# A change to a kernel

A Trainium2 kernel in raw Bass. Each change is traced through the code before it is run; then its result is given, and at the end why.

## The inputs

From the reference program:

~~~python
D_MODEL = 1024
BATCH = 1
SEQ = 512
DEPTH = 1
N_GROUPS = 4
GROUP_WIDTH = D_MODEL // N_GROUPS
HEAD_DIM = 64
GROUP_HEADS = GROUP_WIDTH // HEAD_DIM
CONV_CH = GROUP_WIDTH
CONV_WIDTH = 3
NSA_HEADS = GROUP_HEADS
CMP_LEN = 32
CMP_STRIDE = 16
SLC_LEN = 64
N_SLC = 16
WINDOW = 512
CMP_HIDDEN = GROUP_WIDTH
MLA_HEADS = GROUP_HEADS
Q_LORA = 3 * GROUP_WIDTH // 4
KV_LORA = GROUP_WIDTH // 2
NOPE_DIM = HEAD_DIM
ROPE_DIM = HEAD_DIM // 2
V_DIM = HEAD_DIM
ROPE_THETA = 10000.0
SB_HEADS = GROUP_HEADS
N_BUCKETS = 32
MAX_DISTANCE = 128
D_FF = 4 * D_MODEL
Q_BLOCK = 128
EPS = 1e-6
A_SIZES = [CONV_CH] * 3
NSA_SIZES = [NSA_HEADS * HEAD_DIM] + [HEAD_DIM] * 6 + [3 * NSA_HEADS]
MLA_SIZES = [Q_LORA, KV_LORA, ROPE_DIM]
SB_SIZES = [SB_HEADS * HEAD_DIM] * 3
IN_SIZES = A_SIZES + NSA_SIZES + MLA_SIZES + SB_SIZES
IN_COLS = sum(IN_SIZES)
f32 = jnp.float32
MEM_LEN = 256
HG_HEADS = 4
HG_KEY_DIM = 128
HG_VAL_DIM = 128
HG_KW = HG_HEADS * HG_KEY_DIM
HG_CHUNK = 64
def setup_inputs(seed=0):
    out = dict(first_inputs(seed))
    for name, value in second_inputs(seed + 1).items():
        if name != "x":
            out[name + "_2"] = value
    return out
def setup_inputs(seed=0):
    import zlib
    import numpy as np
    out = dict(_drawn_inputs(seed))
    spreads = {}
    factors = {'conv_b': 6.658,
     'nsa_q_norm': 8.0,
     'nsa_k_norm': 8.0,
     'mla_q_a_norm': 7.111,
     'mla_kv_norm': 5.164,
     'mla_q_norm': 7.855,
     'mla_k_norm': 7.165,
     'out_norm_w': 3.592,
     'norm2_w': 3.543,
     'norm_mix_2': 8.0,
     'lower_bounds_2': 8.0,
     'hg_norm_2': 8.0,
     'attn_sink_2': 8.0,
     'norm_mem_2': 8.0,
     'norm_mem_kv_2': 8.0,
     'norm_ffn_2': 20.468,
     'conv_b_2': 56.433,
     'final_norm_2': 8.039}
    for name, (base, spread) in spreads.items():
        noise = np.random.default_rng([zlib.crc32(name.encode()), seed]).standard_normal(out[name].shape)
        drawn = base * np.exp(spread * noise) if base else spread * noise
        out[name] = __import__('jax').numpy.asarray(drawn.astype(out[name].dtype))
    for name, factor in factors.items():
        out[name] = (out[name] * factor).astype(out[name].dtype)
    return out
~~~

## The kernel

This version passes the check below. Parts that the changes do not touch are left out, as marked.

~~~python
import math
from contextlib import ExitStack
import numpy as np
import concourse.bass as bass
from concourse import mybir
ALU = mybir.AluOpType
ACT = mybir.ActivationFunctionType
AX_X = mybir.AxisListType.X
F32 = mybir.dt.float32
F32R = mybir.dt.float32r
I32 = mybir.dt.int32
U32 = mybir.dt.uint32
P = 128
S = 512
D = 1024
TT = S // P
KT = D // P
EPS = 1e-6
MASKED = -1e30
NO_KEY = 1e28
SLOTS = 3
SLOT = 2048
PAIRS = 2
PART = 1024
# ... lines 25 to 32 left out
def make_consts():
    parts = {}
# ... lines 35 to 38 left out
    row, col = np.arange(P)[:, None], np.arange(P)[None, :]
# ... lines 40 to 74 left out
    at, where = 0, {}
# ... lines 76 to 92 left out
def two_blocks(nc, A, out):
    consts, where, _ = make_consts()
    ctx = ExitStack()
    with ctx:
        def sb(name, cols, dt=F32):
            return ctx.enter_context(nc.sbuf_tensor(name, [P, cols], dt))
        def sem(name):
            return ctx.enter_context(nc.semaphore(name))
        SHARED = where["suffix"][0]
# ... lines 102 to 107 left out
        for names in (b1_names, b2_names):
            at = SHARED
# ... lines 110 to 119 left out
        col_at, at = {}, 0
# ... lines 121 to 123 left out
        def col(name, i=0, rows=slice(0, P)):
            return col_sb[rows, col_at[name] + i:col_at[name] + i + 1]
        ring = sb("ring", SLOTS * SLOT)
        res = sb("res", KT * S)
        w_high = sb("w_high", PAIRS * PART, F32R)
        w_low = sb("w_low", PAIRS * PART, F32R)
        with nc.sbuf_tensor("mem_high", [P, KT * S], F32) as mem_high, \
                nc.sbuf_tensor("mem_low", [P, KT * S], F32) as mem_low:
            pass
        act_high = sb("act_high", KT * S, F32R)
        act_low = sb("act_low", KT * S, F32R)
        with nc.sbuf_tensor("below_rel", [P, 22 * S], F32), nc.sbuf_tensor("rel_parts", [P, 2 * S], F32R) as rel_parts, \
# ... lines 136 to 141 stand in the diff
        rb = sb("rb", 2 * S)
        with nc.sbuf_tensor("last_high", [P, PART], F32R) as last_high, \
                nc.sbuf_tensor("last_low", [P, PART], F32R) as last_low:
            pass
        in_rb = sb("in_rb", S)
        prob = sb("prob", 2 * S)
        prob_t = sb("prob_t", 2 * S)
        small = sb("small", 64)
        level_keys = sb("level_keys", S)
        def tile(buf, i, w=S):
            return buf[:, i * w:(i + 1) * w]
        def xt(k):
            return tile(res, k)
        def nt(k):
            return tile(act_high, k), tile(act_low, k)
        def ar(i, n=1):
            return arena[:, i * S:(i + n) * S]
        bank = [ctx.enter_context(nc.psum_tensor(f"bank{i}", [P, S], F32)) for i in range(8)]
# ... lines 160 to 176 left out
        hidden_used = sem("hidden_used")
        part_high = sem("part_high")
        part_out = sem("part_out")
        w_rounded = sem("w_rounded")
        w_split = sem("w_split")
# ... lines 182 to 187 left out
        taken_dve = sem("taken_dve")
# ... lines 189 to 191 left out
        big_rb = sem("big_rb")
# ... lines 193 to 232 left out
        sb_c = sem("sb_c")
        sb_l = sem("sb_l")
        sb_t = sem("sb_t")
# ... lines 236 to 241 stand in the diff
            ins.then_inc(own[who][1], 1)
            eng.wait_ge(own[who][1], own[who][0])
        def cut(w, r0, rows, c0, cols):
# ... lines 245 to 247 left out
        loads, load_at = [], {}
# ... lines 249 to 302 left out
        def slot(name):
            s = load_at[name] % SLOTS
            return ring[:, s * SLOT:(s + 1) * SLOT]
# ... lines 306 to 311 left out
        def part_list(i):
# ... lines 313 to 317 left out
            for cols, c0, src, *base in loads[i]:
                k, c = src.shape[1], src.shape[2]
                at = base[0] if base else 0
                found.append((dst[:, at:at + k * cols].rearrange("p (k c) -> p k c", c=cols)[:, :, c0:c0 + c], src))
            return found
        parts_of = [3 if x[0][0] == "wq" else len(x) for x in loads]
# ... lines 324 to 329 stand in the diff
        def use_banks(*banks):
            turn_of["banks"], turn_of["next"] = banks, 0
        def plan(name, who, load_name=None, ends=False, in_bank=None):
            if in_bank is None:
                in_bank = turn_of["banks"][turn_of["next"] % len(turn_of["banks"])]
                turn_of["next"] += 1
            bank_at[name] = in_bank
            tile_before[name] = tile_in.get(in_bank)
            tile_in[in_bank] = name
            tile_at[name] = len(tiles)
            tiles.append((name, who))
            if ends:
# ... lines 342 to 351 stand in the diff
            for i in range(2):
                plan(f"{kind}{h}{i}", "dve")
        plan("cq0", "dve", in_bank=4)
# ... lines 355 to 465 left out
            plan(f"mx{m}", "dve")
        for m in range(8):
# ... lines 468 to 478 stand in the diff
        split("ka", "p12", 0)
        split("va", "p12", P)
        for n, first in (("qr", 0), ("z", 2), ("v", 6), ("g", 8)):
            for h in range(8 if n == "z" else 4):
                split(f"{n}{h}", f"p{first + h // 2}", (h % 2) * P)
        for m in range(8):
            for n in ("ga", "gr"):
                split(f"{n}{m}", f"{n}{m // 2}", (m % 2) * P)
# ... lines 487 to 496 stand in the diff
        def taken(eng, name):
            n = tile_at[name]
            who = tiles[n][1]
            eng.wait_ge(taken_act if who == "act" else taken_dve, count(who, n + 1))
# ... lines 501 to 504 left out
        def filled(eng, name):
            eng.wait_ge(tile_filled, tile_at[name] + 1)
            return bank[bank_at[name]]
# ... lines 508 to 535 stand in the diff
                    else:
                        filled(eng, last)
                nc.scalar.activation(part(w_high, name), raw_part(name), ACT.Copy).then_inc(w_rounded, 1)
                next_part["act"] += 1
        PHASE_ENDS = ("s_v1", "wd31", "gr7", "we21")
        def ahead(eng, name):
            i = min(w_part_at[name] + PAIRS, *(w_part_at[e] for e in PHASE_ENDS if w_part_at[e] >= w_part_at[name]))\
                if name not in PHASE_ENDS else w_part_at[name]
            round_weights(eng, part_names[i])
        def low_ahead(eng, name):
            i = w_part_at[name]
            split_on_dve(eng, min(i + PAIRS, *(w_part_at[e] for e in PHASE_ENDS if w_part_at[e] >= i), len(w_parts) - 1))
        def split_on_dve(eng, upto):
# ... lines 549 to 554 stand in the diff
                nc.vector.tensor_tensor(part(w_low, name), raw_part(name), part(w_high, name).bitcast(F32),
                                        ALU.subtract).then_inc(w_split, 1)
                next_part["dve"] += 1
        def split_weights(eng, upto):
            while next_part["pool"] <= w_part_at[upto]:
                i = next_part["pool"]
                name = part_names[i]
                eng.wait_ge(w_rounded, i + 1)
                nc.gpsimd.tensor_tensor(part(w_low, name), raw_part(name), part(w_high, name).bitcast(F32),
                                        ALU.subtract).then_inc(w_split, 1)
                next_part["pool"] += 1
        AB, AV, AQ, KCVC, KSKW, KS2, KW2 = 0, 2, 4, 6, 7, 8, 9
        SZ = 10
# ... lines 568 to 636 left out
        def norm_sums(eng, name):
# ... lines 638 to 642 left out
            for i, a in enumerate(src):
                r0 = a.shape[0]
                at = (2 * (u % 2) + i) * S
# ... lines 646 to 668 left out
        bigs, big_at, split_big_at = [], {}, {}
# ... lines 670 to 694 left out
        def fin_sums(eng, src, first=False, last=False):
            if first:
                taken(eng, "d2n0")
            for t in range(TT):
                ins = nc.tensor.matmul(bank[bank_at["d2n0"]][:, t:t + 1], src[:, t * P:(t + 1) * P], ones[:, 0:1],
# ... lines 700 to 702 left out
        def fin_turn(eng, half, t, ks):
# ... lines 704 to 708 left out
            for k in ks:
                eng.wait_ge(fin_gained, 4 * half + k + 1)
                ins = nc.tensor.transpose(b[:, k * P:(k + 1) * P], ar(8 + 4 * half + k)[:, t * P:(t + 1) * P], ident)
            if KT // 2 - 1 in ks:
                ins.then_inc(fin_mm, 1)
        def fin_factor(eng):
            eng.wait_ge(fin_ss, 1)
            link(eng, "act", nc.scalar.activation(token_rb, bank[bank_at["d2n0"]][:, 0:TT], ACT.Ln, bias=eps_col,
                                                  scale=1.0 / D))
            nc.scalar.activation(token_rb, token_rb, ACT.Exp, scale=-0.5).then_inc(fin_rb, 1)
        acc = ctx.enter_context(nc.sbuf_tensor("acc", [P, S], F32))
# ... lines 720 to 737 left out
        def big_sum(eng, name):
            b = big_at[name]
            w = bigs[b][3]
            for k in range(8):
# ... lines 742 to 744 left out
                if k == 0:
                    if b > 1:
                        eng.wait_ge(big_ss, b - 1)
                    nc.gpsimd.tensor_copy(acc[:, 0:w], s_k).then_inc(big_add, 1)
                else:
                    eng.wait_ge(big_add, n)
                    nc.gpsimd.tensor_tensor(acc[:, 0:w], acc[:, 0:w], s_k, ALU.add).then_inc(big_add, 1)
        def big_total(eng, name):
            b = big_at[name]
            w = bigs[b][3]
            eng.wait_ge(big_add, 8 * b + 8)
            nc.tensor.matmul(bank[BIG_BANK][:, 0:w], ones, acc[:, 0:w], start=True, stop=True).then_inc(big_ss, 1)
        def big_factor(eng, name):
# ... lines 758 to 760 left out
            link(eng, "act", nc.scalar.activation(rb[:, 0:w], bank[BIG_BANK][:, 0:w], ACT.Ln, bias=eps_col,
                                                  scale=1.0 / D))
            nc.scalar.activation(rb[:, 0:w], rb[:, 0:w], ACT.Exp, scale=-0.5).then_inc(big_rb, 1)
        def big_apply(eng, name):
            b = big_at[name]
            src, dst, gain, w = bigs[b]
            eng.wait_ge(big_rb, b + 1)
# ... lines 768 to 773 left out
        def mix_high_again(eng, k):
            eng.wait_ge(mix_tmp, k + 1)
            nt_free(eng, "va", k)
            nc.scalar.activation(nt(k)[0], ar(12 + k), ACT.Copy).then_inc(mix_high, 1)
        def mix_low_again(eng, k):
            high, low = nt(k)
            eng.wait_ge(mix_high, k + 1)
            nc.vector.tensor_tensor(low, ar(12 + k), high.bitcast(F32), ALU.subtract).then_inc(mix_low, 1)
        def gained_high(eng, name, k, last_tile=None):
            src, _, gain, _ = bigs[big_at[name]]
            if last_tile:
                nt_free(eng, last_tile, k)
            nc.scalar.activation(nt(k)[0], src(k), ACT.Copy, scale=col(gain, k)).then_inc(big_high, 1)
        def gained_low(eng, name, k):
            src, _, gain, _ = bigs[big_at[name]]
            high, low = nt(k)
# ... lines 790 to 796 stand in the diff
            else:
                eng.wait_ge(nt_read, 7 * LAST_TILES.index(name) + k + 1)
        def big_ready(eng, name, k):
            eng.wait_ge(big_out, 8 * big_at[name] + k + 1)
# ... lines 801 to 817 left out
        def part_round(eng, name):
            src, (high, _) = splits[split_src_at[name]]
            nc.scalar.activation(high, src, ACT.Copy).then_inc(part_high, 1)
        def part_rest(eng, name):
            src, (high, low) = splits[split_src_at[name]]
            eng.wait_ge(part_high, split_src_at[name] + 1)
            nc.vector.tensor_tensor(low, src, high.bitcast(F32), ALU.subtract).then_inc(part_out, 1)
        def in_parts(eng, name):
            eng.wait_ge(part_out, split_src_at[name] + 1)
        def round_hidden(eng, name, parts, n, before, up, ready=None, then=None):
            for k in range(n):
                if k >= 8:
                    eng.wait_ge(hidden_used, before + k - 7)
                else:
                    nt_free(eng, f"{up}{n - 1}", k)
                if ready:
                    eng.wait_ge(ready, k + 1)
                else:
                    taken(eng, f"{up}{k}")
                part_round(eng, f"{name}{k}")
                if k == 3 and then:
                    then()
# ... lines 840 to 845 stand in the diff
                for qt in range(TT):
                    for kind in ("cmp", "slc", "win"):
                        units.append((kind, h, qt))
# ... lines 849 to 923 left out
        SCALE = {"cmp": 64 ** -0.5, "slc": 64 ** -0.5, "win": 64 ** -0.5, "mla": 96 ** -0.5, "gqa": 64 ** -0.5,
# ... lines 925 to 929 left out
        def shift(eng, u):
            kind, h, qt = units[u]
            scale, w = SCALE[kind], width(u)
# ... lines 933 to 941 left out
            if kind in ("slc", "win"):
                add = strips[:, h * S + (TT - 1 - qt) * P:(h + 1) * S]
# ... lines 944 to 1042 left out
        def attend_pe(eng, u0, u1, ahead_by=3, between=None):
# ... lines 1044 to 1054 left out
        def attend_act(eng, u0, u1, pair_end, between=None):
# ... lines 1056 to 1068 left out
        def attend_dve_early(eng, u0, u1, between=None):
# ... lines 1070 to 1081 left out
        def attend_dve(eng, u0, u1, between=None):
# ... lines 1083 to 1099 left out
        ST_AT = [0, 512, 896, 1152]
# ... lines 1101 to 1166 left out
        QH, FG, VR, GR, QA = 0, 4, 12, 16, 20
# ... lines 1168 to 1176 left out
        low, one_low, low_e = cols2[:, 0:8], cols2[:, 8:16], cols2[:, 16:32]
# ... lines 1178 to 1180 left out
        padded = [ar(22, 3)[:, 520 * i:520 * i + S + 2] for i in range(2)]
        conv_c, conv_e = (ar(25), ar(26)), (ar(27), ar(28))
# ... lines 1183 to 1220 left out
        conv2_out = sem("conv2_out")
        conv2_silu = sem("conv2_silu")
# ... lines 1223 to 1501 left out
        by_tile("nffn", A["norm_ffn_2"][0])
        for j in range(3):
            rows_of("cw2", A["conv_w_2"][0, j].rearrange("(k p) -> k p", p=P), 22 * j)
        by_tile("cb2", A["conv_b_2"][0])
        by_tile("fin", A["final_norm_2"])
        gain_load = column_loads.pop(0)
        cw2 = cw2_sb[:, :].rearrange("p (a c) -> p a c", c=64)
# ... lines 1509 to 1540 left out
        def _(eng):
# ... lines 1542 to 1571 left out
            for k in range(8):
                eng.wait_ge(mem_sq, k // 2 + 1)
                a = acc[:, 0:256]
                ins = nc.gpsimd.tensor_tensor(a, a, mem_square(k), ALU.add) if k else \
# ... lines 1576 to 1578 left out
            ins.then_inc(mem_sum, 1)
# ... lines 1580 to 1591 left out
            eng.dma_start(pos_i.bitcast(I32), A["positions_2"].to_broadcast([P, S])).then_inc(pos_in, 16)
# ... lines 1593 to 1602 left out
            eng.dma_start(rb[:, :], A["consts"][:, c0:c0 + 2 * S]).then_inc(carry_in, 16)
# ... lines 1604 to 1612 left out
            eng.wait_ge(mem_k_stored, 16)
            eng.wait_ge(mem_v_stored, 64)
            eng.dma_start(ar(16, 4), mem_k_dram).then_inc(mem_back, 16)
# ... lines 1616 to 1621 stand in the diff
            def turn_input(k):
                eng.wait_ge(x_in[k // 4], 16)
                b = open_tile(eng, f"x{k}")
# ... lines 1625 to 1630 left out
            nc.tensor.transpose(bank[7][0:P, 0:KT], row_stage[0:KT, 0, :], ident[0:KT, 0:KT]).then_inc(cols_turned, 1)
            square_sum(eng, 0)
            square_sum(eng, 1)
# ... lines 1634 to 1640 stand in the diff
                    if big:
                        big_ready(eng, big, k)
                    if parts:
                        in_parts(eng, f"{parts}{k}")
                    if name == "qr0":
                        eng.wait_ge(mix_low, k + 1)
                    a_high, a_low = nt(k)
                    passes = ((high, a_high), (high, a_low), (low, a_high))
                    for n, (w, a) in enumerate(passes):
                        last = nc.tensor.matmul(b[0:rows, :], w[:, k, 0:rows], a, start=k == 0 and n == 0,
                                                stop=k == KT - 1 and n == 2)
                    if name in LAST_TILES and k < KT - 1:
                        last.then_inc(nt_read, 1)
                if KT - 1 in ks:
                    last.then_inc(tile_filled, 1)
# ... lines 1656 to 1671 left out
            def down(name, hidden_name, parts, n, between=None):
                banks = [open_tile(eng, f"{name}{m}") if m < 4 else bank[m] for m in range(KT)]
                def step(k, m):
                    (a_high, a_low), w = nt(k % 8), [part(x, f"{parts}{k}")[:, m, :] for x in (w_high, w_low)]
                    for p, (w_, a) in enumerate(((w[0], a_high), (w[0], a_low), (w[1], a_high))):
                        ins = nc.tensor.matmul(banks[m][:, :], w_, a, start=k == 0 and p == 0,
                                               stop=k == n - 1 and p == 2)
# ... lines 1679 to 1687 stand in the diff
                    step(n - 2, m)
                    step(n - 1, m).then_inc(tile_filled, 1)
                    if between:
# ... lines 1691 to 1958 left out
            def att_branch(m, k):
# ... lines 1960 to 1962 left out
                at = 256 * k + (m % 2) * P
                ins = nc.tensor.matmul(bank[bank_at[f"att{m}"]][:, :], slot(f"ba{m // 2}")[:, at:at + P], ar(QA + k),
# ... lines 1965 to 1982 left out
            def rec_branch(m, k):
# ... lines 1984 to 1987 left out
                at = 512 * k + (m % 4) * P
                ins = nc.tensor.matmul(bank[bank_at[f"rec{m}"]][:, :], slot(f"br{m // 4}")[:, at:at + P], ar(QH + k),
                                       start=k == 0, stop=k == 3)
                if k == 3:
                    ins.then_inc(tile_filled, 1)
# ... lines 1993 to 2004 left out
            for m in range(8):
                features(f"memq{m}", big="mem" if m == 0 else None)
                if m == 0:
                    big_total(eng, "mem")
            taken(eng, "memq7")
            eng.wait_ge(mem_back, 32)
            attend_pe(eng, N_GQA, N_ALL)
# ... lines 2012 to 2023 stand in the diff
                        fin_turn(eng, 0, t, range(4))
            down("d2n", "e", "we", 22, first_half)
            eng.wait_ge(fin_sq, 7)
            fin_sums(eng, tile(sq, 2), first=True)
# ... lines 2028 to 2037 left out
        def _(eng):
            nc.scalar.preload_act_table_set("natural_log_exp_and_others")
            def take(name, dst, rows=P, w=S, func=ACT.Copy, scale=1.0, bias=0.0):
                b = filled(eng, name)
                nc.scalar.activation(dst, b[0:rows, 0:w], func, scale=scale, bias=bias).then_inc(taken_act, 1)
# ... lines 2043 to 2335 left out
            def pair_end_mem(eng, u):
                _, h, qt = units[u]
                if qt == TT - 1:
                    take_heads(eng, u, [ar(2 * h), ar(2 * h + 1)])
                    eng.wait_ge(head_out, 12 + 2 * h)
                    for i in range(2):
                        part_round(eng, f"o{2 * h + i}")
            attend_act(eng, N_GQA, N_ALL, pair_end_mem)
# ... lines 2344 to 2363 stand in the diff
            eng.wait_ge(fin_rb, 1)
            for t in range(TT):
                eng.wait_ge(fin_mm, t + 1)
                nc.scalar.activation(ar(2 * t), bank[bank_at[FIN_BANK[0, t]]][:, :], ACT.Copy,
                                     scale=token_rb[:, t:t + 1]).then_inc(fin_act, 1)
        @block.vector
        def _(eng):
# ... lines 2371 to 2374 left out
            def take(name, dst, rows=P, w=S):
                b = filled(eng, name)
                nc.vector.tensor_copy(dst, b[0:rows, 0:w]).then_inc(taken_dve, 1)
# ... lines 2378 to 2380 left out
            nc.vector.tensor_copy(col_sb[:, 0:KT], bank[7][:, 0:KT]).then_inc(cols_out, 1)
# ... lines 2382 to 2393 left out
            for h in range(4):
                ins = nc.vector.tensor_scalar(rel_rep[0:32, h, :], ones[0:32], rel_sb[0:32, h:h + 1], 8.0,
# ... lines 2396 to 2399 left out
            nc.vector.tensor_tensor(rel_low, whole, rel_high.bitcast(F32), ALU.subtract).then_inc(bias_rep, 1)
            eng.wait_ge(big_rb, 1)
            def take_normed(name, dst, rows=P):
                b = filled(eng, name)
                nc.vector.tensor_tensor(dst, b[0:rows, :], in_rb[0:rows, :], ALU.mult).then_inc(taken_dve, 1)
# ... lines 2405 to 2419 left out
            def rope(r, src, dsts, rows):
                eng.wait_ge(turned, r + 1)
                t1, t2 = rope_scratch[rows, 0:S], rope_scratch[rows, S:2 * S]
# ... lines 2423 to 2775 left out
            for m in range(8):
                b = filled(eng, f"rec{m}")
                eng.wait_ge(gate_sig, 2 * m + 2)
                dve.tensor_tensor(gate_at(m), b[:, :], gate_at(m), ALU.mult).then_inc(taken_dve, 1)
                taken(eng, f"rec{m}")
                dve.tensor_tensor(merge_at(m), merge_at(m), gate_at(m), ALU.add).then_inc(merged, 1)
# ... lines 2782 to 2785 left out
            for m in range(8):
                b = filled(eng, f"memq{m}")
                eng.wait_ge(big_rb, big_at["mem"] + 1)
                dve.tensor_tensor(ar(MEMQ + m), b[:, :], rb[:, 0:S], ALU.mult).then_inc(taken_dve, 1)
# ... lines 2790 to 2803 left out
            def conv2(m):
                g, c = padded[m % 2], conv_c[m % 2]
                b = filled(eng, f"g2_{m}")
                eng.wait_ge(big_rb, big_at["ffn2"] + 1)
                if m >= 2:
                    eng.wait_ge(conv2_out, m - 1)
                dve.tensor_tensor(g[:, 1:S + 1], b[:, :], rb[:, 0:S], ALU.mult).then_inc(taken_dve, 1)
                taken(eng, f"g2_{m}")
                w = [col("cw2", 22 * j + m) for j in range(3)]
# ... lines 2813 to 2832 stand in the diff
            split_on_dve(eng, w_part_at["we21"])
            for k in range(8):
                add_to_residual(f"d2n{k}", k)
# ... lines 2836 to 2862 left out
~~~

## The check

Each version is built for the chip and then run in the instruction-level simulator with its race detector on. The run must end, and the outputs must be finite and agree with the reference within bounds. A version can fail by a data race, a semaphore race, a deadlock, NaN or inf, wrong values, a read of memory that it has not written, or a refusal by the build. The simulator fills memory that was never written with NaN and refuses most reads of bytes that still belong to an earlier tile. The race detector takes semaphore waits and drains, with what follows from them, as order. Queue order serves between TensorE's matmuls and transposes, except in the row-tile case below; on another engine it does not order a compute instruction's write after an earlier compute instruction's read, whatever the distance. It also counts as data races, when nothing orders them, two engines on one PSUM bank and 32-partition quadrant, reads included; two matmuls from different row tiles of one tiling mode into one bank and quadrant; and two Pool instructions in which different Q7 cores both read or both write the same 16 partitions, the cores being counted from each operand's start partition. A wait on an engine's compute instruction covers its earlier compute instructions. Most reads of SBUF or PSUM bytes last written under another tensor's name are refused, padding included.

## Change 1, to the kernel above

~~~diff
--- before.py
+++ after.py
@@ -136,6 +136,8 @@
                 nc.sbuf_tensor("below_hot", [P, 2 * S], F32), nc.sbuf_tensor("hot_r", [P, 4 * S], F32R) as hot_r:
             pass
         arena = sb("arena", 32 * S)
+        with nc.sbuf_tensor("blocks_r", [P, 12 * S], F32R) as blocks_r:
+            pass
         strips = sb("strips", 4 * S)
         cmp_bias = sb("cmp_bias", 4 * S)
         sq = sb("sq", 4 * S)
@@ -236,6 +238,20 @@
         sb_e = sem("sb_e")
         sb_a = sem("sb_a")
         sb_o = sem("sb_o")
+        gained = sem("gained")
+        tok_sum = sem("tok_sum")
+        blk_high = sem("blk_high")
+        blk_low = sem("blk_low")
+        row_sum = sem("row_sum")
+        pool_low = sem("pool_low")
+        prod_done = sem("prod_done")
+        pair_first = sem("pair_first")
+        pair_sum = sem("pair_sum")
+        pair_mid = sem("pair_mid")
+        pair_left = sem("pair_left")
+        pair_cross = sem("pair_cross")
+        conv_first = sem("conv_first")
+        pair_out = sem("pair_out")
         own = {"act": [0, act_own], "dve": [0, dve_own], "pool": [0, pool_own]}
         def link(eng, who, ins):
             own[who][0] += 1
@@ -324,6 +340,14 @@
         def slot_ready(eng, name):
             i = load_at[name]
             eng.wait_ge(slot_in[i % SLOTS], 16 * sum(parts_of[j] for j in range(i % SLOTS, i + 1, SLOTS)))
+        FAST = 19
+        S2_T2, A11_B11, S3_T3, S1_T1, A12_B21, A22_T4, S4_B22 = range(7)
+        fast_order = [(n, j) for n in range(FAST) for j in range(7)]
+        fast_at = {x: i for i, x in enumerate(fast_order)}
+        def fast_load(n):
+            return f"u2_{1 + n // 2}" if n % 2 == 0 else f"g2_{2 + n // 2}"
+        def product_done(eng, n, j):
+            eng.wait_ge(prod_done, fast_at[n, j] + 1)
         tiles, tile_at, bank_at = [], {}, {}
         tile_before, tile_in = {}, {}
         turn_of = {"banks": (0, 1, 2, 3), "next": 0}
@@ -342,10 +366,24 @@
                 released[load_at[load_name]] = ("tile", len(tiles))
         released = {}
         w_parts, w_part_at = [], {}
+        on_pool = set()
+        fast_part = {}
+        def lows_before(i):
+            return sum(j not in on_pool for j in range(i))
         def split(name, load_name, c0, cols=P, last=None):
             w_part_at[name] = len(w_parts)
             w_parts.append((load_name, c0, cols, last or name))
-            released[load_at[load_name]] = ("split", len(w_parts))
+            released[load_at[load_name]] = ("split", lows_before(len(w_parts)))
+        def split_fast(q):
+            n, j = fast_order[q]
+            name = f"fast{q}"
+            fast_part[name] = q
+            w_part_at[name] = len(w_parts)
+            if j in (A11_B11, A12_B21):
+                on_pool.add(len(w_parts))
+            w_parts.append((fast_load(n), 0, 64, name))
+            if j == S4_B22:
+                released[load_at[fast_load(n)]] = ("split", lows_before(len(w_parts)))
         for k in range(KT):
             plan(f"x{k}", "dve")
         def plan_bias(h, kind):
@@ -468,11 +506,9 @@
             plan(f"memq{m}", "dve", f"mem_q{m // 2}", m % 2 == 1)
         for m in range(8):
             plan(f"memo{m}", "dve")
-        for i in range(11):
-            plan(f"g2_{2 * i}", "dve")
-            plan(f"g2_{2 * i + 1}", "dve", f"g2_{i}", True)
-            plan(f"u2_{2 * i}", "dve")
-            plan(f"u2_{2 * i + 1}", "dve", f"u2_{i}", True)
+        for n, i in (("g2_", 0), ("u2_", 0), ("g2_", 1)):
+            plan(f"{n}{2 * i}", "dve")
+            plan(f"{n}{2 * i + 1}", "dve", f"{n}{i}", True)
         plan_down("d2n")
         for h in range(4):
             split(f"qa{h}", f"p{10 + h // 2}", (h % 2) * P)
@@ -487,10 +523,11 @@
         for n, load_name in (("mx", "mix"), ("memq", "mem_q"), ("memo", "mem_o")):
             for m in range(8):
                 split(f"{n}{m}", f"{load_name}{m // 2}", (m % 2) * P)
-        for i in range(11):
-            for n in ("g2_", "u2_"):
-                for j in range(2):
-                    split(f"{n}{2 * i + j}", f"{n}{i}", j * P)
+        for n, i in (("g2_", 0), ("u2_", 0), ("g2_", 1)):
+            for j in range(2):
+                split(f"{n}{2 * i + j}", f"{n}{i}", j * P)
+        for q in range(len(fast_order)):
+            split_fast(q)
         split_rows("we", "d2_", 22, "d2n")
         def count(who, n):
             return sum(w == who for _, w in tiles[:n])
@@ -508,28 +545,62 @@
         def wait_released(eng, i):
             kind, value = released[i]
             eng.wait_ge({"tile": tile_filled, "split": w_split, "cmp": cmp_read}[kind], value)
+        sum_tmp = ((tile(prob, 0), tile(prob, 1)), (tile(prob_t, 0), tile(prob_t, 1)))
+        def row_block(n, i, j):
+            return slot(fast_load(n)).rearrange("p (k c) -> p k c", c=256)[:, 4 * j:4 * j + 4, i * P:(i + 1) * P]
+        def packed(x, c=P):
+            return x.rearrange("p (k c) -> p k c", c=c)
+        def fast_raw(n, j):
+            return {S2_T2: packed(sum_tmp[1][n % 2]), A11_B11: row_block(n, 0, 0), S3_T3: row_block(n, 1, 0),
+                    S1_T1: packed(sum_tmp[0][n % 2]), A12_B21: row_block(n, 0, 1), A22_T4: row_block(n, 1, 1),
+                    S4_B22: packed(sum_tmp[1][n % 2])}[j]
         def raw_part(name):
+            if name in fast_part:
+                return fast_raw(*fast_order[fast_part[name]])
             load_name, c0, cols, _ = w_parts[w_part_at[name]]
             if cols == D:
                 return slot(load_name)[:, c0:c0 + D].rearrange("p (k c) -> p k c", c=P)
             return slot(load_name).rearrange("p (k c) -> p k c", c=256)[:, :, c0:c0 + cols]
         LAST_PARTS = ("wd31", "we21")
         part_names = list(w_part_at)
-        in_pairs = [name for name in part_names if name not in LAST_PARTS]
+        in_pairs = [name for name in part_names if name not in LAST_PARTS and name not in fast_part]
+        in_pairs.insert(in_pairs.index("we0"), "")
         pair_at = {name: i for i, name in enumerate(in_pairs)}
         def part(buf, name):
             cols = min(w_parts[w_part_at[name]][2], P)
+            if name in fast_part:
+                at = (2 * (pair_at["g2_2"] % PAIRS) + fast_part[name]) % 4 * S
+                return packed(buf[:, at:at + S])
             if name in LAST_PARTS:
                 return (last_high if buf is w_high else last_low)[:, :].rearrange("p (k c) -> p k c", c=cols)
             at = (pair_at[name] % PAIRS) * PART
             return buf[:, at:at + KT * cols].rearrange("p (k c) -> p k c", c=cols)
+        sum_order = [(0, S1_T1), (0, S2_T2), (0, S3_T3)]
+        for n in range(FAST):
+            if n + 1 < FAST:
+                sum_order += [(n + 1, S1_T1), (n + 1, S2_T2)]
+            sum_order.append((n, S4_B22))
+            if n + 1 < FAST:
+                sum_order.append((n + 1, S3_T3))
+        sum_at = {x: i for i, x in enumerate(sum_order)}
         next_part = {"act": 0, "pool": 1, "dve": 0}
         def round_weights(eng, upto):
             while next_part["act"] <= w_part_at[upto]:
                 i = next_part["act"]
                 name = part_names[i]
                 slot_ready(eng, w_parts[i][0])
-                if name not in LAST_PARTS and pair_at[name] >= PAIRS:
+                if name in fast_part:
+                    q = fast_part[name]
+                    n, j = fast_order[q]
+                    if (n, j) in sum_at:
+                        eng.wait_ge(row_sum, sum_at[n, j] + 1)
+                    if q >= 4:
+                        eng.wait_ge(prod_done, q - 3)
+                    else:
+                        filled(eng, f"g2_{2 + q // 2}")
+                elif name in ("we0", "we1"):
+                    eng.wait_ge(prod_done, len(fast_order) - 1 + int(name[2:]))
+                elif name not in LAST_PARTS and pair_at[name] >= PAIRS:
                     last = w_parts[w_part_at[in_pairs[pair_at[name] - PAIRS]]][3]
                     if isinstance(last, int):
                         eng.wait_ge(hidden_used, last)
@@ -549,6 +620,9 @@
             while next_part["dve"] <= upto:
                 i = next_part["dve"]
                 name = part_names[i]
+                if i in on_pool:
+                    next_part["dve"] += 1
+                    continue
                 eng.wait_ge(w_rounded, i + 1)
                 if name == "wo0":
                     eng.wait_ge(w_split, i)
@@ -790,7 +864,7 @@
             eng.wait_ge(big_high, 8 * split_big_at[name] + k + 1)
             nc.vector.scalar_tensor_tensor(low, src(k), col(gain, k), high.bitcast(F32), ALU.mult, ALU.subtract)\
                 .then_inc(big_out, 1)
-        LAST_TILES = ("wo7", "up31", "va", "mx7", "memo7", "u2_21")
+        LAST_TILES = ("wo7", "up31", "va", "mx7", "memo7", "g2_3")
         def nt_free(eng, name, k):
             if k == KT - 1:
                 filled(eng, name)
@@ -840,6 +914,72 @@
                 if k >= 3:
                     round_weights(eng, f"{parts}{k - 1}")
             round_weights(eng, f"{parts}{n - 1}")
+        TOK_RAW = (ar(16, 2), ar(18, 2), ar(20, 2), ar(29, 2))
+        def token_block(i, j):
+            return packed(ar(8 + 4 * i, 4), S)[:, :, 256 * j:256 * (j + 1)]
+        def tok_raw(j):
+            if j in (A11_B11, A12_B21, S4_B22):
+                return token_block(*{A11_B11: (0, 0), A12_B21: (1, 0), S4_B22: (1, 1)}[j])
+            return packed(TOK_RAW[{S1_T1: 0, S2_T2: 1, S3_T3: 2, A22_T4: 3}[j]], 256)
+        BLOCK_ORDER = (A11_B11, S2_T2, S3_T3, S1_T1, A12_B21, A22_T4, S4_B22)
+        FRESH = (A11_B11, S2_T2, S3_T3)
+        RENEWED = (S1_T1, A12_B21, A22_T4, S4_B22)
+        def tok_part(j):
+            if j in FRESH:
+                at = 4 * S * FRESH.index(j)
+                return packed(blocks_r[:, at:at + 2 * S], 256), packed(blocks_r[:, at + 2 * S:at + 4 * S], 256)
+            at = 2 * S * RENEWED.index(j)
+            return packed(act_high[:, at:at + 2 * S], 256), packed(act_low[:, at:at + 2 * S], 256)
+        def block_high(eng, j):
+            if j in (A11_B11, A12_B21, S4_B22):
+                eng.wait_ge(gained, 4 if j == A11_B11 else KT)
+            else:
+                eng.wait_ge(tok_sum, {S1_T1: 0, S2_T2: 1, S3_T3: 2, A22_T4: 3}[j] + 1)
+            if j in RENEWED:
+                nt_free(eng, "g2_3", 2 * RENEWED.index(j) + 1)
+            nc.scalar.activation(tok_part(j)[0], tok_raw(j), ACT.Copy).then_inc(blk_high, 1)
+        def block_low(eng, j):
+            high, low = tok_part(j)
+            eng.wait_ge(blk_high, BLOCK_ORDER.index(j) + 1)
+            nc.vector.tensor_tensor(low, tok_raw(j), high.bitcast(F32), ALU.subtract).then_inc(blk_low, 1)
+        def fast_bank(n, j):
+            return bank[4 * ((n + 1) % 2) + {S2_T2: 0, A11_B11: 0, S3_T3: 1, S1_T1: 1, A12_B21: 2, A22_T4: 3, S4_B22: 3}[j]]
+        def pair_kept(n):
+            return in_rb[:, 256 * (n % 2):256 * (n % 2) + 256]
+        def pair_total(n):
+            return acc[:, 256 * (n % 2):256 * (n % 2) + 256]
+        def pair_totals(n):
+            return (ar(31), level_keys[:, :])[n % 2]
+        def fast_dst(n):
+            if n % 2:
+                two = ar(22, 3)[:, 257:257 + 528].rearrange("p (a c) -> p a c", c=264)[:, :, 0:256]
+                return padded[0][:, 1:257], two, padded[1][:, 257:513]
+            m = 2 + n
+            both = ar(m, 2)
+            return both[:, 0:256], packed(both[:, 256:768], 256), both[:, 768:1024]
+        def keep_first(eng, n):
+            product_done(eng, n, A11_B11)
+            if n >= 2:
+                eng.wait_ge(pair_left, n - 1)
+            nc.scalar.activation(pair_kept(n), fast_bank(n, A11_B11)[:, 0:256], ACT.Copy).then_inc(pair_first, 1)
+        def add_first(eng, n):
+            eng.wait_ge(pair_first, n + 1)
+            nc.vector.tensor_tensor(pair_total(n), fast_bank(n, S2_T2)[:, 256:512], pair_kept(n), ALU.add)                .then_inc(pair_sum, 1)
+        def right_corner(eng, n):
+            product_done(eng, n, S1_T1)
+            b = fast_bank(n, S1_T1)
+            eng.wait_ge(pair_sum, n + 1)
+            total = pair_total(n).unsqueeze(1).to_broadcast([P, 2, 256])
+            link(eng, "dve", nc.vector.tensor_tensor(packed(pair_totals(n), 256), packed(b[:, :], 256), total, ALU.add))
+            nc.vector.tensor_tensor(fast_dst(n)[2], b[:, 0:256], pair_totals(n)[:, 256:512], ALU.add).then_inc(pair_mid, 1)
+        def left_corner(eng, n):
+            product_done(eng, n, A12_B21)
+            nc.vector.tensor_tensor(fast_dst(n)[0], fast_bank(n, A12_B21)[:, 0:256], pair_kept(n), ALU.add)                .then_inc(pair_left, 1)
+        def cross_corners(eng, n):
+            product_done(eng, n, S4_B22)
+            eng.wait_ge(pair_mid, n + 1)
+            b = packed(fast_bank(n, S4_B22)[:, :], 256)
+            nc.vector.tensor_tensor(fast_dst(n)[1], b, packed(pair_totals(n), 256), ALU.add).then_inc(pair_cross, 1)
         units = []
         for hp in range(2):
             for h in (2 * hp, 2 * hp + 1):
@@ -1616,6 +1756,48 @@
             eng.dma_start(ar(20, 4), mem_v_dram).then_inc(mem_back, 16)
             big_sum(eng, "mem")
             big_sum(eng, "ffn2")
+            def row_sums(n, first):
+                pool = nc.gpsimd
+                one, two = packed(sum_tmp[0][n % 2]), packed(sum_tmp[1][n % 2])
+                if first:
+                    slot_ready(eng, fast_load(n))
+                    if n >= 2:
+                        eng.wait_ge(w_split, lows_before(w_part_at[f"fast{fast_at[n - 2, S4_B22]}"] + 1))
+                    pool.tensor_tensor(one, row_block(n, 1, 0), row_block(n, 1, 1), ALU.add).then_inc(row_sum, 1)
+                    eng.wait_ge(row_sum, sum_at[n, S1_T1] + 1)
+                    pool.tensor_tensor(two, one, row_block(n, 0, 0), ALU.subtract).then_inc(row_sum, 1)
+                else:
+                    pool.tensor_tensor(row_block(n, 1, 0), row_block(n, 0, 0), row_block(n, 1, 0), ALU.subtract)\
+                        .then_inc(row_sum, 1)
+            def last_row_sum(n):
+                two = packed(sum_tmp[1][n % 2])
+                eng.wait_ge(w_split, lows_before(w_part_at[f"fast{fast_at[n, S2_T2]}"] + 1))
+                nc.gpsimd.tensor_tensor(two, row_block(n, 0, 1), two, ALU.subtract).then_inc(row_sum, 1)
+            def row_low(n, j):
+                name = f"fast{fast_at[n, j]}"
+                eng.wait_ge(w_rounded, w_part_at[name] + 1)
+                nc.gpsimd.tensor_tensor(part(w_low, name), raw_part(name), part(w_high, name).bitcast(F32),
+                                        ALU.subtract).then_inc(pool_low, 1)
+            row_sums(0, True)
+            t1, t2, t3, t4 = (packed(x, 256) for x in TOK_RAW)
+            eng.wait_ge(gained, 4)
+            nc.gpsimd.tensor_tensor(t1, token_block(0, 1), token_block(0, 0), ALU.subtract).then_inc(tok_sum, 1)
+            eng.wait_ge(gained, KT)
+            eng.wait_ge(tok_sum, 1)
+            nc.gpsimd.tensor_tensor(t2, token_block(1, 1), t1, ALU.subtract).then_inc(tok_sum, 1)
+            nc.gpsimd.tensor_tensor(t3, token_block(1, 1), token_block(0, 1), ALU.subtract).then_inc(tok_sum, 1)
+            eng.wait_ge(tok_sum, 2)
+            nc.gpsimd.tensor_tensor(t4, token_block(1, 0), t2, ALU.subtract).then_inc(tok_sum, 1)
+            row_sums(0, False)
+            row_low(0, A11_B11)
+            for n in range(FAST):
+                if n + 1 < FAST:
+                    row_sums(n + 1, True)
+                row_low(n, A12_B21)
+                last_row_sum(n)
+                if n + 1 < FAST:
+                    row_low(n + 1, A11_B11)
+                    row_sums(n + 1, False)
         @block.tensor
         def _(eng):
             eng.wait_ge(const_in, 16)
@@ -1634,7 +1816,7 @@
             def features(name, rows=P, big=None, parts=None, ks=range(KT)):
                 if 0 in ks:
                     open_tile(eng, name)
-                    eng.wait_ge(w_split, w_part_at[name] + 1)
+                    eng.wait_ge(w_split, lows_before(w_part_at[name] + 1))
                 b = bank[bank_at[name]]
                 high, low = part(w_high, name), part(w_low, name)
                 for k in ks:
@@ -1679,9 +1861,12 @@
                     return ins
                 for k in range(n):
                     in_parts(eng, f"{hidden_name}{k}")
-                    eng.wait_ge(w_split, w_part_at[f"{parts}{k}"] + 1)
+                    eng.wait_ge(w_split, lows_before(w_part_at[f"{parts}{k}"] + 1))
                     if k < n - 2:
                         for m in range(KT):
+                            if name == "d2n" and k == 0 and m in (0, 4):
+                                eng.wait_ge(pair_left, FAST - (m == 0))
+                                eng.wait_ge(pair_cross, FAST - (m == 0))
                             last = step(k, m)
                         last.then_inc(hidden_used, 1)
                 for m in range(KT):
@@ -2012,12 +2197,42 @@
             eng.wait_ge(head_out, 18)
             for m in range(8):
                 features(f"memo{m}", parts="o" if m == 0 else None)
-            for i in range(11):
-                for n in ("g2_", "u2_"):
-                    for j in range(2):
-                        features(f"{n}{2 * i + j}", big="ffn2" if (i, n, j) == (0, "g2_", 0) else None)
-                        if (i, n, j) == (0, "g2_", 0):
-                            big_total(eng, "ffn2")
+            for n, i in (("g2_", 0), ("u2_", 0), ("g2_", 1)):
+                for j in range(2):
+                    features(f"{n}{2 * i + j}", big="ffn2" if (i, n, j) == (0, "g2_", 0) else None)
+                    if (i, n, j) == (0, "g2_", 0):
+                        big_total(eng, "ffn2")
+            def fast_product(q):
+                n, j = fast_order[q]
+                name = f"fast{q}"
+                i = w_part_at[name]
+                if i in on_pool:
+                    eng.wait_ge(pool_low, 2 * n + (1 if j == A11_B11 else 2))
+                else:
+                    eng.wait_ge(w_split, lows_before(i + 1))
+                eng.wait_ge(blk_low, BLOCK_ORDER.index(j) + 1)
+                if j == S2_T2 and n == 1:
+                    taken(eng, "g2_3")
+                if n >= 2:
+                    if j == S2_T2:
+                        eng.wait_ge(pair_sum, n - 1)
+                    if j == S3_T3:
+                        eng.wait_ge(pair_mid, n - 1)
+                    if j == A12_B21:
+                        eng.wait_ge(pair_left, n - 1)
+                    if j == A22_T4:
+                        eng.wait_ge(pair_cross, n - 1)
+                b = fast_bank(n, j)
+                at = 256 if j in (S2_T2, S3_T3, A22_T4) else 0
+                high, low = part(w_high, name), part(w_low, name)
+                b_high, b_low = tok_part(j)
+                for k in range(4):
+                    for p, (w, a) in enumerate(((high, b_high), (high, b_low), (low, b_high))):
+                        last = nc.tensor.matmul(b[:, at:at + 256], w[:, k, :], a[:, k, :],
+                                                start=k == 0 and p == 0, stop=k == 3 and p == 2)
+                last.then_inc(prod_done, 1)
+            for q in range(len(fast_order)):
+                fast_product(q)
             def first_half(m):
                 if m == 6:
                     for t in range(TT):
@@ -2344,20 +2559,75 @@
             big_norm_behind("ffn2", "memo", "g2_0")
             nc.scalar.preload_act_table_set("silu_and_others")
             eng.wait_ge(pads, 1)
-            for m in range(22):
+            def round_fast(q):
+                if q < len(fast_order):
+                    round_weights(eng, f"fast{q}")
+            def silu(m):
+                eng.wait_ge(conv2_out, m + 1)
+                if 2 <= m < 4:
+                    taken(eng, f"u2_{m - 2}")
+                elif m >= 4:
+                    eng.wait_ge(pair_out, m // 2 - 1)
+                nc.scalar.activation(conv_e[m % 2], conv_c[m % 2], ACT.Silu).then_inc(conv2_silu, 1)
+            def conv_start(m):
+                if m % 2 == 0:
+                    eng.wait_ge(pair_left, m - 2)
+                    eng.wait_ge(pair_cross, m - 2)
+                eng.wait_ge(conv2_silu, m - 1)
+                nc.scalar.activation(conv_c[m % 2], padded[m % 2][:, 0:S], ACT.Identity, scale=col("cw2", m),
+                                     bias=col("cb2", m)).then_inc(conv_first, 1)
+            for m in range(2):
                 filled(eng, f"g2_{m}")
                 ahead(eng, f"g2_{m}")
-                if m % 2:
-                    for i in (m - 1, m):
-                        eng.wait_ge(conv2_out, i + 1)
-                        if i >= 2:
-                            taken(eng, f"u2_{i - 2}")
-                        nc.scalar.activation(conv_e[i % 2], conv_c[i % 2], ACT.Silu).then_inc(conv2_silu, 1)
-                    for i in (m - 1, m):
-                        if i < 21:
-                            ahead(eng, f"u2_{i}")
+            for m in range(2):
+                silu(m)
+            ahead(eng, "u2_0")
+            block_high(eng, A11_B11)
+            round_weights(eng, "g2_3")
+            block_high(eng, S2_T2)
+            round_fast(0)
+            round_fast(1)
+            block_high(eng, S3_T3)
+            block_high(eng, S1_T1)
+            silu(2)
+            block_high(eng, A12_B21)
+            round_fast(2)
+            block_high(eng, A22_T4)
+            block_high(eng, S4_B22)
+            for n in range(FAST):
+                s0 = 7 * n
+                round_fast(s0 + 3)
+                if n % 2 == 0 and n:
+                    conv_start(n + 2)
+                    conv_start(n + 3)
+                if n % 2:
+                    silu(n + 2)
+                round_fast(s0 + 4)
+                keep_first(eng, n)
+                round_fast(s0 + 5)
+                round_fast(s0 + 6)
+                if n % 2 == 0:
+                    silu(n + 2 if n else 3)
+                round_fast(s0 + 7)
+                round_fast(s0 + 8)
+                round_fast(s0 + 9)
+            silu(21)
             nc.scalar.preload_act_table_set("natural_log_exp_and_others")
-            round_hidden(eng, "e", "we", 22, 30, "u2_", None, lambda: ahead(eng, "u2_21"))
+            def hidden_free(k):
+                if k >= KT:
+                    eng.wait_ge(hidden_used, 30 + k - 7)
+                else:
+                    product_done(eng, FAST - 1, RENEWED[k // 2])
+            for k in range(22):
+                hidden_free(k)
+                if k < 2:
+                    taken(eng, f"u2_{k}")
+                else:
+                    eng.wait_ge(pair_out, k // 2)
+                part_round(eng, f"e{k}")
+                if k >= 3:
+                    round_weights(eng, f"we{k - 1}")
+            round_weights(eng, "we21")
             for k in range(KT):
                 fin_square(eng, k)
             fin_factor(eng)
@@ -2813,20 +3083,80 @@
                 link(eng, "dve", dve.tensor_scalar(c, g[:, 0:S], w[0], col("cb2", m), ALU.mult, ALU.add))
                 link(eng, "dve", dve.scalar_tensor_tensor(c, g[:, 1:S + 1], w[1], c, ALU.mult, ALU.add))
                 dve.scalar_tensor_tensor(c, g[:, 2:S + 2], w[2], c, ALU.mult, ALU.add).then_inc(conv2_out, 1)
-            for i in range(11):
-                for m in (2 * i, 2 * i + 1):
-                    conv2(m)
-                    low_ahead(eng, f"g2_{m}")
-                for m in (2 * i, 2 * i + 1):
-                    x = conv_e[m % 2]
-                    eng.wait_ge(conv2_silu, m + 1)
-                    link(eng, "dve", dve.tensor_tensor(x, x, rb[:, 0:S], ALU.mult))
-                    if m == 21:
-                        for k in range(4):
-                            part_rest(eng, f"e{k}")
-                    b = filled(eng, f"u2_{m}")
-                    dve.tensor_tensor(ar(m), x, b[:, :], ALU.mult).then_inc(taken_dve, 1)
-                    low_ahead(eng, f"u2_{m}")
+            def normed_block(k):
+                eng.wait_ge(big_rb, big_at["ffn2"] + 1)
+                dve.scalar_tensor_tensor(ar(8 + k), xt(k), col("nffn", k), rb[:, 0:S], ALU.mult, ALU.mult)\
+                    .then_inc(gained, 1)
+            def times_gate(m):
+                x = conv_e[m % 2]
+                eng.wait_ge(conv2_silu, m + 1)
+                link(eng, "dve", dve.tensor_tensor(x, x, rb[:, 0:S], ALU.mult))
+                b = filled(eng, f"u2_{m}")
+                dve.tensor_tensor(ar(m), x, b[:, :], ALU.mult).then_inc(taken_dve, 1)
+            def low_fast(q):
+                if q < len(fast_order):
+                    split_on_dve(eng, w_part_at[f"fast{q}"])
+            def conv_tap(m, j):
+                g, c = padded[m % 2], conv_c[m % 2]
+                if j == 1:
+                    eng.wait_ge(conv_first, m - 3)
+                ins = dve.scalar_tensor_tensor(c, g[:, j:S + j], col("cw2", 22 * j + m), c, ALU.mult, ALU.add)
+                if j == 1:
+                    link(eng, "dve", ins)
+                else:
+                    ins.then_inc(conv2_out, 1)
+            def gate_pair(n):
+                eng.wait_ge(conv2_silu, n + 4)
+                eng.wait_ge(pair_left, n + 1)
+                eng.wait_ge(pair_cross, n + 1)
+                dve.tensor_tensor(ar(2 + n, 2), ar(2 + n, 2), ar(27, 2), ALU.mult).then_inc(pair_out, 1)
+            for m in range(2):
+                conv2(m)
+                low_ahead(eng, f"g2_{m}")
+                for k in range(4 * m, 4 * m + 4):
+                    normed_block(k)
+            times_gate(0)
+            low_ahead(eng, "u2_0")
+            block_low(eng, A11_B11)
+            times_gate(1)
+            split_on_dve(eng, w_part_at["g2_3"])
+            conv2(2)
+            block_low(eng, S2_T2)
+            low_fast(1)
+            block_low(eng, S3_T3)
+            block_low(eng, S1_T1)
+            low_fast(2)
+            block_low(eng, A12_B21)
+            block_low(eng, A22_T4)
+            block_low(eng, S4_B22)
+            for n in range(FAST):
+                s0 = 7 * n
+                low_fast(s0 + 3)
+                if n:
+                    cross_corners(eng, n - 1)
+                if n % 2:
+                    gate_pair(n - 1)
+                low_fast(s0 + 5)
+                if n == 0:
+                    conv2(3)
+                add_first(eng, n)
+                if n % 2 == 0 and n:
+                    conv_tap(n + 2, 1)
+                low_fast(s0 + 6)
+                if n % 2 == 0 and n:
+                    conv_tap(n + 2, 2)
+                right_corner(eng, n)
+                low_fast(s0 + 7)
+                if n % 2 == 0 and n:
+                    conv_tap(n + 3, 1)
+                left_corner(eng, n)
+                low_fast(s0 + 9)
+                if n % 2 == 0 and n:
+                    conv_tap(n + 3, 2)
+            for k in range(4):
+                part_rest(eng, f"e{k}")
+            cross_corners(eng, FAST - 1)
+            gate_pair(FAST - 1)
             for k in range(4, 22):
                 split_on_dve(eng, w_part_at[f"we{k - 2}"])
                 part_rest(eng, f"e{k}")
~~~

### Trace

1. Hunks in order.
- `blocks_r`: a closed allocation of 12*S columns placed after `arena`, over strips, cmp_bias and sq.
- Fourteen semaphores.
- `FAST=19`, seven products per weight pair, `fast_order` of 133 entries.
- Weight parts: `on_pool`, `lows_before`, `split_fast`; plans keep only g2_0, g2_1, u2_0, u2_1, g2_2, g2_3.
- `sum_tmp` in prob and prob_t; `fast_raw`; quarters of w_high and w_low; `sum_order`; new waits in `round_weights`; DVE skips Pool parts.
- `LAST_TILES` ends in g2_3.
- Block helpers: banks 0 to 7, in_rb, acc, ar(31), level_keys, the padded buffers.
- Pool: row sums, token sums, `row_low`. TensorE: `fast_product` and waits in `down`.
- ACT: a new loop with `conv_start`, `silu` and hidden rounding. DVE: normed blocks, taps, corners, `gate_pair`.

2. Algebra. Pool forms S1=A21+A22, S2=S1-A11, S3=A11-A21, S4=A12-S2, T1=B12-B11, T2=B22-T1, T3=B22-B12, T4=B21-T2. `right_corner` gives [P5+U2, P7+U2], where U2 is A11B11+S2T2. `cross_corners` adds S4B22 to the first and A22T4 to the second, which are C12 and C21; C22 is S1T1 plus the second. All four corners are right. For odd n, `two` starts at 257 with pitch 264, so its second run is 521:777, which is padded[1][1:257]. The layout agrees.

3. Do the quarter slots collide? Let a = pair_at["g2_2"]. Part q sits at (2a+q)%4. q=0,1 replace g2_2 and q=2,3 replace g2_3, each behind `filled(eng, f"g2_{2 + q // 2}")`. Later parts wait prod_done q-3, so product q-4 is finished. The placeholder "" puts we0 at a+3, the half last held by q=130 and 131; it waits 132. we1 covers q=129 and 132 and waits 133. Both fit.

4. Counts on Pool. The row_sum order is (0,S1),(0,S2),(0,S3), then (1,S1),(1,S2),(0,S4),(1,S3), ending with (18,S4). Pool issues exactly that. pool_low for A11 is 2n+1 and for A12 is 2n+2, matching `fast_product`. A Pool read of its own earlier sum has a wait: row_sum for `two`, w_split of S2 for `last_row_sum`, tok_sum 1 and 2 for T2 and T4. The in-place S3 write follows a wait on the S1 sum that read A21. The GPSIMD Engine Reference of the Trainium skill asks for such waits between Pool cores; they are present.

5. Ring release. `released` for a fast load is the w_split count at S4's low. That low needs row_sum (n,S4), issued after the Pool low of A12, so Pool reads are covered. ACT and DVE reads come earlier too.

6. PSUM. n=0 uses banks 4 to 7, n=1 banks 0 to 3, alternating after that. S2 is written at 256:512, then A11 with start at 0:256. The PSUM page of the Trainium skill says a first_mm clears bits, not data, and S2's group is closed by then, so its sum survives. Reuse at n>=2 waits pair_sum, pair_mid, pair_left and pair_cross n-1, which name block n-2. `down` waits 18 for banks 0 to 3 and 19 for banks 4 to 7, with n=17 and n=18 in those halves. n=0's banks are covered for the big-norm sum, since blk_low follows gained, which follows big_rb. The bank list for g2 and u2 is left out.

7. `blocks_r` over sq: `block_high(S3_T3)` waits tok_sum 3, which needs gained 8, hence big_rb and the Pool sums of squares. Every FRESH part is written before it is read under that name. Renewed parts wait nt_read from g2_3 at k=1, 3, 5 and for the last `filled`. These agree with two S-wide tiles per part.

8. Now the silu sequence on ACT. Which m does each call get? Before the loop: `for m in range(2): silu(m)`, then `silu(2)`. n=0: `silu(n + 2 if n else 3)` is silu(3), bringing conv2_silu to 4. n=1: `if n % 2: silu(n + 2)` is silu(3) again. n=2 gives silu(4), n=3 silu(5), a middle n=8 gives silu(10), n=18 silu(20), then silu(21). Thus channel 3 runs twice, and there are 23 increments instead of 22.

9. Is the second silu(3) harmless? It writes `conv_e[1]`, ar(28). Its waits are conv2_out 4 and `taken(eng, "u2_1")`; the pair_out branch starts at m=4. DVE at n=1 runs `low_fast(10)`, `cross_corners(0)`, then `gate_pair(0)`: `wait_ge(conv2_silu, 4)`, pair_left 1, pair_cross 1, then a read of ar(27,2), which includes ar(28). The four increments come from silu(0), silu(1), silu(2) and the first silu(3). The fifth is not waited for.

10. Could another chain order them? `low_fast(10)` on DVE waits w_rounded for part 10, which ACT issues before the duplicate. pair_left and pair_cross are DVE's own. In the other direction, between the first silu(3) and the duplicate ACT issues `round_fast(7)` to `round_fast(10)`, whose prod_done waits reach 7. `gate_pair(0)` raises pair_out, which ACT next reads at silu(4). Nothing orders the duplicate's write with the DVE read, in either direction. This is a data race on ar(28).

11. The shifted count spreads. `gate_pair(2)` waits conv2_silu 6. The increments are now silu(0..3), the duplicate, then silu(4) as the sixth. silu(5) is the seventh, issued at n=3 beside `gate_pair(2)`, so ar(28) can be read before silu(5) fills it. The same holds for each later pair. `conv_start(6)` waits 5, no longer covering silu(4), whose read of conv_c[0] precedes that write on ACT, where queue order gives nothing for a write after a read.

12. Does a hang come earlier? A surplus increment only loosens waits. `silu(4)` waits pair_out 1, given by `gate_pair(0)` in DVE's n=1. `conv_start(4)` needs pair_left 2 and pair_cross 2; cross_corners(1) stands at the head of DVE's n=2 after low_fast(17), which ACT rounds before conv_start. At the tail, part_rest e0 to e3 precede cross_corners(18); ACT rounds e3 before we2, the first to wait for hidden_used. No cycle is found. Operands are legal: Pool touches only SBUF, and each DVE instruction reads PSUM once.

13. Weighing. The algebra, slots, banks and Pool counts hold. The duplicate silu(3) is unconditional and leaves accesses of ar(28) unordered on every schedule, first against `gate_pair(0)` and then for later pairs. Wrong values may also follow, but the forecast is that the race detector objects first.

Verdict before the run: it fails with a data race (chance of passing: 4 in 100).

### Result

The version failed with a data race.

~~~text
RaceCondition: Single-core race (core 0)
READ(arena) without proper synchronization with prior op WRITE(arena) which is Activation instruction #992, but this READ is only synchronized with Activation instructions through #991.
Prior Instruction I-12523 : ACT Activation wait:S[taken_dve]>=167 out=[dt.float32@arena_set+14336:[[16384, 128], [1, 512]]] in=[dt.float32@arena_set+13312:[[16384, 128], [1, 512]], 0, 1, 0] func=ActivationFunctionType.Silu  update:S[conv2_silu]++1
Current Instruction I-16223 : DVE TensorTensor wait:S[pair_cross]>=1 out=[dt.float32@arena_set+1024:[[16384, 128], [1, 1024]]] in=[dt.float32@arena_set+1024:[[16384, 128], [1, 1024]], dt.float32@arena_set+13824:[[16384, 128], [1, 1024]]] op=AluOpType.mult  update:S[pair_out]++1
~~~

## Trying a fix

Steps 8 to 10 found this fault. Activation #992 is the duplicate `silu(3)`: it writes arena_set+14336, `ar(28)`, under taken_dve 167. I-16223 is `gate_pair(0)`, reading `ar(27, 2)` from +13824, ordered only through #991. Channel 3 must run once, so the odd call has to skip n=1.

~~~diff
--- before.py
+++ after.py
@@ -2601,5 +2601,5 @@
                     conv_start(n + 2)
                     conv_start(n + 3)
-                if n % 2:
+                if n % 2 and n > 1:
                     silu(n + 2)
                 round_fast(s0 + 4)
~~~

ACT now runs channels 0 to 21 once each, so `conv2_silu` ends at 22. `gate_pair(0)` waits 4 and `gate_pair(18)` waits 22, and `conv_start(m)` at m-1 covers silu(m-2). Fewer increments could expose a wait too high, yet silu(5) is issued before `gate_pair(2)` needs 6, and no cycle appears. The remaining risk is a second fault in the blocks, banks or left-out lines that the first race hid. Chance of passing: 88 in 100.

The patched version passed the check.

The run confirms that the check accepts the kernel once channel 3 is gated once; nothing was run on a chip. It does not show separately that `gate_pair(2)` and later pairs were misordered before. The patch cures the fault: it removes a repeated write, adds no wait and gives up no part of the change. Skipping the call at n=0 instead, and keeping the one at n=1, would be another place to mend.

## Why change 1 failed

The deciding rule, from the check, is that a wait on one engine's compute instructions covers the increments up to its value and that engine's earlier compute instructions, so a fifth `silu` stays outside a wait for 4. Before the change one loop called `silu` once per channel, and each wait for m + 1 named its own tile. The duplicate `silu(3)` writes the values that ar(28) already holds, since `conv_c[1]` is unchanged until `conv_start(5)`. The wrong values on a chip would come from the shifted count: `gate_pair(2)` could multiply by the old contents of ar(28).

The trace in hindsight. Steps 8 to 10 decided it, and their reading of the counts holds.

Step 11 is false in part: "no longer covering silu(4)", taken as leaving `conv_start(6)` unordered. `conv_start(6)` also waits `pair_cross` 4, raised by `cross_corners(3)`, which DVE issues after `gate_pair(2)` waited `conv2_silu` 6. In the failing version the sixth increment is silu(4), so that read is ordered.

Step 11's other fault, the read of silu(5)'s tile by `gate_pair(2)`, was not reported. It is real by the counts, and the patched version lacks it because silu(5) is the sixth increment there. "The same holds for each later pair" is false for the last pair: `gate_pair(18)` follows `part_rest` of e0 to e3 on DVE, whose `part_high` waits cover silu(21), because ACT issues it before `part_round` of e0. The pass of the patched version also settles the doubts on slots, banks and a hang for the simulator.

To carry over. When a software-pipelined loop has calls peeled ahead of it and a special case for its first trip, list the index of every call over the first trips and compare the running increment count with each consumer's wait value.
